# A change to a kernel

A Trainium2 kernel in Tile for eight cores. Each change is traced through the code before it is run; then its result is given, and at the end why.

## The inputs

From the reference program:

~~~python
D_MODEL = 1024
BATCH = 1
SEQ = 256
DEPTH = 2
GRID_W = 64
MIX_W = D_MODEL
EPS = 1e-6
D_RNN = MIX_W
RNN_BLOCKS = 4
RNN_BW = D_RNN // RNN_BLOCKS
CONV_A_W = 4
CONV_A_LEFT = 2
LRU_C = 8.0
N_HEADS = 8
N_KV = 2
HEAD_DIM = MIX_W // N_HEADS
GROUP = N_HEADS // N_KV
ROPE_THETA = 10000.0
Q_BLOCK = 128
D_CONV = MIX_W
CONV_C_W = 3
CONV_C_LEFT = 1
N_BRANCH = 3
IN_SIZES = (D_RNN, D_RNN,
            N_HEADS * HEAD_DIM, N_KV * HEAD_DIM, N_KV * HEAD_DIM, N_HEADS * HEAD_DIM,
            D_CONV, D_CONV, D_CONV, D_CONV,
            N_BRANCH * D_MODEL)
N_IN = sum(IN_SIZES)
kernel_name = "hybrid_rglru_gqa_shortconv_encoder"
_drawn_inputs = setup_float32
def setup_float32(seed: int = 0) -> dict:
    key = jax.random.key(0)
    ks = jax.random.split(key, 20)
    f32 = jnp.float32
    nrm = lambda k, shp, s: jax.random.normal(k, shp, f32) * s
    a8 = jax.random.uniform(ks[12], (DEPTH, 2, D_RNN), f32, minval=0.9, maxval=0.999)
    a = a8 ** (1.0 / LRU_C)
    lam = jnp.log(a) - jnp.log1p(-a)
    return {
        "x": nrm(ks[0], (BATCH, SEQ, D_MODEL), 1.0),
        "c": nrm(ks[1], (BATCH, D_MODEL), 1.0),
        "w_ada": nrm(ks[2], (DEPTH, D_MODEL, 3 * D_MODEL), 0.5 * D_MODEL ** -0.5),
        "b_ada": nrm(ks[3], (DEPTH, 3 * D_MODEL), 0.01),
        "norm_g": 1.0 + nrm(ks[4], (DEPTH, D_MODEL), 0.02),
        "w_in": nrm(ks[5], (DEPTH, D_MODEL, N_IN), D_MODEL ** -0.5),
        "conv_a_w": nrm(ks[6], (DEPTH, CONV_A_W, D_RNN), CONV_A_W ** -0.5),
        "conv_a_b": nrm(ks[7], (DEPTH, D_RNN), 0.01),
        "w_rg": nrm(ks[8], (DEPTH, 2, RNN_BLOCKS, RNN_BW, RNN_BW), RNN_BW ** -0.5),
        "b_rg": nrm(ks[9], (DEPTH, 2, D_RNN), 0.01),
        "w_ig": nrm(ks[10], (DEPTH, 2, RNN_BLOCKS, RNN_BW, RNN_BW), RNN_BW ** -0.5),
        "b_ig": nrm(ks[11], (DEPTH, 2, D_RNN), 0.01),
        "lru_lam": lam,
        "q_norm_g": 1.0 + nrm(ks[13], (DEPTH, HEAD_DIM), 0.02),
        "k_norm_g": 1.0 + nrm(ks[14], (DEPTH, HEAD_DIM), 0.02),
        "conv_c_w": nrm(ks[15], (DEPTH, CONV_C_W, D_CONV), CONV_C_W ** -0.5),
        "w_branch": nrm(ks[16], (DEPTH, N_BRANCH, MIX_W, D_MODEL), MIX_W ** -0.5),
        "w_out": nrm(ks[17], (DEPTH, D_MODEL, D_MODEL), D_MODEL ** -0.5),
    }
def setup_float32(seed=0):
    import zlib
    import numpy as np
    out = dict(_drawn_inputs(seed))
    spreads = {}
    factors = {'conv_a_b': 3.445, 'b_rg': 51.629, 'b_ig': 8.0, 'q_norm_g': 8.0, 'k_norm_g': 8.0}
    for name, (base, spread) in spreads.items():
        noise = np.random.default_rng([zlib.crc32(name.encode()), seed]).standard_normal(out[name].shape)
        drawn = base * np.exp(spread * noise) if base else spread * noise
        out[name] = __import__('jax').numpy.asarray(drawn.astype(out[name].dtype))
    for name, factor in factors.items():
        out[name] = (out[name] * factor).astype(out[name].dtype)
    return out
def setup_inputs():
    return {k: jnp.asarray(v).astype(jnp.bfloat16) for k, v in setup_float32(0).items()}
~~~

## The kernel

This version passes the check below.

~~~python
import numpy as np
from concourse import mybir
import concourse.bass as bass
BF = mybir.dt.bfloat16
F32 = mybir.dt.float32
ALU = mybir.AluOpType
AF = mybir.ActivationFunctionType
AX = mybir.AxisListType
S, D, L = 256, 1024, 2
EPS = 1e-6
ALL8 = ("core_a", "core_b", "hbm")
GROUPS = [list(range(8))]
OFF = {"xa": 0, "ga": 1024, "q": 2048, "k": 3072, "v": 3328, "gb": 3584, "xc": 4608,
       "bc": 5632, "cc": 6656, "gc": 7680, "m0": 8704, "m1": 9728, "m2": 10752}
def input_shard_spec():
    return {
        "w_ada": (None, None, ALL8),
        "b_ada": (None, ALL8),
        "conv_a_w": (None, None, ("core_a", "core_b")),
        "conv_a_b": (None, ("core_a", "core_b")),
        "w_rg": (None, None, ("core_a", "core_b"), None, "hbm"),
        "w_ig": (None, None, ("core_a", "core_b"), None, "hbm"),
        "b_rg": (None, None, ALL8),
        "b_ig": (None, None, ALL8),
        "lru_lam": (None, None, ALL8),
        "conv_c_w": (None, None, ALL8),
        "w_branch": (None, None, None, ALL8),
        "w_out": (None, None, ALL8),
    }
def rope_tables():
    half = 64
    inv = 10000.0 ** (-np.arange(0, half, 2, dtype=np.float32) / half)
    s = np.arange(S)
    ar = (s // 64).astype(np.float32)[:, None] * inv
    ac = (s % 64).astype(np.float32)[:, None] * inv
    cos = np.concatenate([np.cos(ar), np.cos(ar), np.cos(ac), np.cos(ac)], axis=1)
    sin = np.concatenate([np.sin(ar), -np.sin(ar), np.sin(ac), -np.sin(ac)], axis=1)
    return np.stack([cos, sin]).astype(np.float32)
PA = {"bada": (0, 6), "ng": (6, 16)}
PB = {}
_n = 0
for _nm, _c in (("caw", 16), ("cab", 4), ("brg", 4), ("big", 4), ("lam", 4), ("ccw", 6)):
    PB[_nm] = (_n, _c)
    _n += _c
NPA, NPB = 22, _n
DEPTH = 2
def ins_of(i):
    return getattr(i, "ins", i)
def kernel(tc, ins, outs):
    nc = tc.nc
    out = outs[0]
    from contextlib import ExitStack
    with ExitStack() as es:
        P = es.enter_context(tc.sbuf_pool(name="persist", bufs=1))
        W = es.enter_context(tc.sbuf_pool(name="work", bufs=1))
        W2 = es.enter_context(tc.sbuf_pool(name="work2", bufs=2))
        PM = es.enter_context(tc.psum_pool(name="pmm", bufs=8))
        pid_sp = nc.sync.partition_id()
        pid_dve = nc.vector.partition_id()
        pid_pool = nc.gpsimd.partition_id()
        def bank(nm, dt=F32):
            return PM.tile([128, 512 if dt == F32 else 1024], dt, name=nm, tag="mm")
        def rsqrt(y, x, shape):
            I32 = mybir.dt.int32
            t = W2.tile(shape, F32, name="nt%d" % shape[1])
            nc.vector.tensor_scalar(y.bitcast(I32), x.bitcast(I32), -0.5, float(0x5F3759DF), ALU.mult, ALU.add)
            for _ in range(2):
                nc.vector.tensor_tensor(t[:], y, y, ALU.mult)
                nc.vector.scalar_tensor_tensor(t[:], t[:], -0.5, x, ALU.mult, ALU.mult)
                nc.vector.scalar_tensor_tensor(y, t[:], 1.5, y, ALU.add, ALU.mult)
        xn = P.tile([128, 2, 1024], BF, name="xn")
        nc.scalar.dma_start(out=xn[:], in_=ins["x"][0].rearrange("(b p) d -> p b d", p=128))
        ct = P.tile([128, 8], BF, name="ct")
        nc.sync.dma_start(out=ct[:], in_=ins["c"][0].rearrange("(p k) -> p k", k=8))
        ident_d = nc.inline_tensor(np.eye(128, dtype=np.float32), name="ident_f")
        ident_f = P.tile([128, 128], F32, name="ident_f_sb")
        nc.sync.dma_start(out=ident_f[:], in_=ident_d[:])
        wada = []
        for l in range(L):
            wada.append(P.tile([128, 8, 384], BF, name=f"wada{l}"))
        for h in range(2):
            nc.sync.dma_start(out=wada[0][:, 4 * h:4 * h + 4], in_=ins["w_ada"][0].rearrange("(p k) c -> p k c", k=8)[:, 4 * h:4 * h + 4])
        prow = {0: P.tile([NPA, 128], BF, name="prowA"), 1: P.tile([NPB, 128], BF, name="prowB")}
        def prl(nm, ap, eng=None):
            g, T = (0, PA) if nm in PA else (1, PB)
            o, c = T[nm]
            (eng or nc.sync).dma_start(out=prow[g][o:o + c, :], in_=ap)
        prl("bada", ins["b_ada"].rearrange("l (j p) -> (l j) p", p=128), nc.scalar)
        prl("ng", ins["norm_g"].rearrange("l (k p) -> (l k) p", p=128), nc.scalar)
        rope_d = nc.inline_tensor(rope_tables(), name="rope")
        rope = P.tile([128, 2, 2, 128], F32, name="rope_sb")
        gqk = P.tile([128, 2, 2, 128], BF, name="gqk")
        GRP = ("xc", "cc", "gc", "bc", "gb", "ga", "m2", "m0", "m1")
        WT = []
        wq = []
        def wload(out, in_, l):
            d = nc.sync.dma_start(out=out, in_=in_)
            wq.append(d)
            if l == 1 and len(wq) > DEPTH:
                tc.add_manual_dep(ins_of(d), ins_of(wq[-1 - DEPTH]).name, mybir.DependencyInfo(mybir.DependencyClass.Sync, mybir.DependencyReason.DATA), reason="throttle")
        for l in range(L):
            wr = ins["w_in"][l].rearrange("(k p) c -> p k c", p=128)
            w = {}
            w["xa"] = P.tile([128, 8, 256], BF, name=f"wxa{l}")
            w["qkv"] = P.tile([128, 8, 384], BF, name=f"wqkv{l}")
            for g in GRP:
                w[g] = P.tile([128, 8, 128], BF, name=f"w{g}{l}")
            w["rg"] = P.tile([128, 2, 2, 128], BF, name=f"wrg{l}")
            w["ig"] = P.tile([128, 2, 2, 128], BF, name=f"wig{l}")
            w["br"] = P.tile([128, 3, 8, 128], BF, name=f"wbr{l}")
            w["out"] = P.tile([128, 8, 128], BF, name=f"wout{l}")
            WT.append(w)
            wload(out=w["xa"][:], in_=wr[:, :, bass.ds((pid_sp // 2) * 256, 256)], l=l)
            wload(out=w["qkv"][:, :, 0:128], in_=wr[:, :, bass.ds(OFF["q"] + pid_sp * 128, 128)], l=l)
            if l == 0:
                prl("caw", ins["conv_a_w"].rearrange("l t (j p) -> (l t j) p", p=128))
                prl("cab", ins["conv_a_b"].rearrange("l (j p) -> (l j) p", p=128))
                prl("brg", ins["b_rg"].rearrange("l r p -> (l r) p"))
                prl("big", ins["b_ig"].rearrange("l r p -> (l r) p"))
                prl("lam", ins["lru_lam"].rearrange("l r p -> (l r) p"))
                prl("ccw", ins["conv_c_w"].rearrange("l t p -> (l t) p"))
            wload(out=w["qkv"][:, :, 128:256], in_=wr[:, :, bass.ds(OFF["k"] + (pid_sp // 4) * 128, 128)], l=l)
            wload(out=w["qkv"][:, :, 256:384], in_=wr[:, :, bass.ds(OFF["v"] + (pid_sp // 4) * 128, 128)], l=l)
            if l == 0:
                nc.sync.dma_start(out=rope[:], in_=rope_d[:].rearrange("t (b p) d -> p t b d", p=128))
                nc.sync.dma_start(out=gqk[:, :, 0], in_=ins["q_norm_g"][:, :].partition_broadcast(128))
                nc.sync.dma_start(out=gqk[:, :, 1], in_=ins["k_norm_g"][:, :].partition_broadcast(128))
            for r in range(2):
                wload(out=w["rg"][:, r], in_=ins["w_rg"][l, r, 0].rearrange("(j p) c -> p j c", p=128), l=l)
            for r in range(2):
                wload(out=w["ig"][:, r], in_=ins["w_ig"][l, r, 0].rearrange("(j p) c -> p j c", p=128), l=l)
            for g in GRP:
                wload(out=w[g][:], in_=wr[:, :, bass.ds(OFF[g] + pid_sp * 128, 128)], l=l)
            for b in (2, 1, 0):
                wload(out=w["br"][:, b], in_=ins["w_branch"][l, b].rearrange("(p k) c -> p k c", k=8), l=l)
            wload(out=w["out"][:], in_=ins["w_out"][l].rearrange("(p k) c -> p k c", k=8), l=l)
            if l == 0:
                wload(out=wada[1][:], in_=ins["w_ada"][1].rearrange("(p k) c -> p k c", k=8), l=1)
        GB = {nm: P.tile([128, 8, S], BF, name="g_" + nm) for nm in ("yc", "ya", "yb", "mg")}
        MALL = [P.tile([128, 8, 3], F32, name=f"mall{l}") for l in range(L)]
        SG = P.tile([128, 8, 2], F32, name="sg")
        HT1 = P.tile([128, 8, S], BF, name="hT1")
        FIN = [P.tile([128, 1024], BF, name=f"fin{b}") for b in range(2)]
        cur = {}
        def open_block(bufs, n):
            cur["cm"] = tc.collective(replica_groups=GROUPS, shared_outs=[b[:] for b in bufs], sems=n)
            cur["cc"] = cur["cm"].__enter__()
        def close_block():
            cur["cm"].__exit__(None, None, None)
        def bcast(i, dst, src, pat):
            cc = cur["cc"]
            cc.remote_dma_broadcast_einops(dst[:], src, remote_sem=cc.sems[i], repeat=pat, sizes=({"b": 8} if "(a b)" in pat else None))
            cc.wait_inc(cc.sems[i], 16, acquire=[dst[:]])
            return dst
        NL = mybir.EngineType
        open_block([MALL[0], GB["yc"], GB["ya"], GB["yb"], GB["mg"], MALL[1], SG, HT1], 8)
        es1 = ExitStack()
        es1.enter_context(tc.manual_schedule(engines={NL.PE, NL.Activation, NL.DVE}))
        ident = P.tile([128, 128], BF, name="ident")
        nc.vector.tensor_copy(ident[:], ident_f[:])
        ones = P.tile([128, 128], BF, name="ones")
        nc.vector.memset(ones[:], 1.0)
        onesf = P.tile([128, 128], F32, name="onesf")
        nc.gpsimd.memset(onesf[:], 1.0)
        xap = P.tile([128, 2, S + 4], BF, name="xap")
        nc.gpsimd.memset(xap[:], 0.0)
        vcp = P.tile([128, S + 2], BF, name="vcp")
        nc.gpsimd.memset(vcp[:], 0.0)
        warm = P.tile([128, 1], F32, name="warm")
        nc.scalar.activation(warm[:], onesf[:, 0:1], AF.Tanh)
        ss = W.tile([128, 2], F32, name="ss")
        scr = W.tile([128, 2, 1024], BF, name="scr", tag="big")
        nc.scalar.activation(scr[:, 0], xn[:, 0], AF.Square, accum_out=ss[:, 0:1])
        nc.vector.scalar_tensor_tensor(scr[:, 1], xn[:, 1], 1.0, xn[:, 1], ALU.mult, ALU.mult, accum_out=ss[:, 1:2])
        def hilo_diag(rs, nm):
            hi = W.tile([128, 2], BF, name="hi" + nm)
            hif = W.tile([128, 2], F32, name="hif" + nm)
            lof = W.tile([128, 2], F32, name="lof" + nm)
            dg = W.tile([128, 2, 2, 128], BF, name="dg" + nm)
            nc.vector.tensor_copy(hi[:], rs)
            nc.vector.tensor_copy(hif[:], hi[:])
            nc.vector.tensor_tensor(lof[:], rs, hif[:], ALU.subtract)
            for b in range(2):
                nc.vector.tensor_scalar(dg[:, b, 0], ident[:], hif[:, b:b + 1], None, ALU.mult)
                nc.vector.tensor_scalar(dg[:, b, 1], ident[:], lof[:, b:b + 1], None, ALU.mult)
            return dg
        ptA = P.tile([128, NPA], F32, name="ptA")
        ppA = bank("ppA", BF)
        nc.tensor.transpose(ppA[:, 0:NPA], prow[0][:], ident[0:NPA, 0:NPA])
        nc.vector.tensor_copy(ptA[:], ppA[:, 0:NPA])
        G1, SH, HG, OWN = {}, {}, {}, {}
        def mods_a(l):
            mp = bank(f"modp{l}")
            for j in range(3):
                for k in range(8):
                    nc.tensor.matmul(mp[:, j:j + 1], lhsT=wada[l][:, k, j * 128:(j + 1) * 128], rhs=ct[:, k:k + 1],
                                     start=(k == 0), stop=(k == 7))
            ms = P.tile([128, 3], F32, name=f"mods{l}")
            nc.vector.tensor_tensor(ms[:], mp[:, 0:3], ptA[:, 3 * l:3 * l + 3], ALU.add)
            bcast(0 if l == 0 else 5, MALL[l], ms[:], "R p f -> S p R f")
        def mods_b(l):
            mf = MALL[l][:].rearrange("p r f -> p (r f)")
            g1 = P.tile([128, 8], F32, name=f"g1_{l}")
            nc.vector.scalar_tensor_tensor(g1[:], mf[:, 8:16], 1.0, ptA[:, 6 + 8 * l:14 + 8 * l], ALU.add, ALU.mult)
            hg = P.tile([128, 1], F32, name=f"hg_{l}")
            nc.vector.tensor_scalar(hg[:], mf[:, bass.ds(16 + pid_dve, 1)], 0.5, None, ALU.mult)
            own = P.tile([128, 2], F32, name=f"own_{l}")
            nc.vector.tensor_copy(own[:, 0:1], g1[:, bass.ds(pid_dve, 1)])
            nc.vector.tensor_copy(own[:, 1:2], mf[:, bass.ds(pid_dve, 1)])
            G1[l], SH[l], HG[l], OWN[l] = g1, mf[:, 0:8], hg, own
        ms_ = W.tile([128, 2], F32, name="ms_")
        nc.vector.tensor_scalar(ms_[:], ss[:], 1.0 / D, EPS, ALU.mult, ALU.add)
        rs = W.tile([128, 2], F32, name="rs")
        rsqrt(rs[:], ms_[:], [128, 2])
        mods_a(0)
        dg0 = hilo_diag(rs[:], "0")
        ptB = P.tile([128, NPB], F32, name="ptB")
        def col(nm, i):
            o, _ = PB[nm]
            return ptB[:, o + i:o + i + 1]
        hb = P.tile([128, 8], F32, name="hb")
        lc1 = P.tile([128, 4], F32, name="lc1")
        dga = [P.tile([128, 2, 4, 128], BF, name=f"dga{l}") for l in range(L)]
        dgc = [P.tile([128, 3, 128], BF, name=f"dgc{l}") for l in range(L)]
        ctab = [P.tile([128, 2, 2, 128], F32, name=f"ctab{l}") for l in range(L)]
        stab = [P.tile([128, 2, 2, 128], F32, name=f"stab{l}") for l in range(L)]
        def params_b():
            ppB = bank("ppB", BF)
            nc.tensor.transpose(ppB[:, 0:NPB], prow[1][:], ident[0:NPB, 0:NPB])
            nc.vector.tensor_copy(ptB[:], ppB[:, 0:NPB])
            o, _ = PB["brg"]
            nc.vector.tensor_scalar(hb[:], ptB[:, o:o + 8], 0.5, None, ALU.mult)
        sp = P.tile([128, 4, 4], F32, name="sp")
        def softplus_a():
            o, c = PB["lam"]
            lam = ptB[:, o:o + c]
            nc.vector.scalar_tensor_tensor(sp[:, 0, :], lam, -1.0, lam, ALU.mult, ALU.min)
            nc.vector.tensor_scalar(sp[:, 3, :], lam, -1.0, 0.0, ALU.mult, ALU.max)
            nc.scalar.activation(sp[:, 1, :], sp[:, 0, :], AF.Exp)
            nc.scalar.activation(sp[:, 2, :], sp[:, 1, :], AF.Ln, bias=1.0)
            nc.scalar.activation(warm[:], onesf[:, 0:1], AF.Tanh)
        def softplus_b():
            nc.vector.tensor_tensor(sp[:, 3, :], sp[:, 3, :], sp[:, 2, :], ALU.add)
            nc.vector.tensor_scalar(lc1[:], sp[:, 3, :], -4.0, None, ALU.mult)
        def diags(l):
            for j in range(2):
                for t in range(4):
                    nc.vector.tensor_scalar(dga[l][:, j, t], ident[:], col("caw", l * 8 + t * 2 + j), None, ALU.mult)
            for t in range(3):
                nc.vector.tensor_scalar(dgc[l][:, t], ident[:], col("ccw", l * 3 + t), None, ALU.mult)
        def tables(l):
            for b in range(2):
                for t in range(2):
                    nc.gpsimd.tensor_tensor(ctab[l][:, b, t], rope[:, 0, b], gqk[:, l, t], ALU.mult)
                    nc.gpsimd.tensor_tensor(stab[l][:, b, t], rope[:, 1, b], gqk[:, l, t], ALU.mult)
        hT = P.tile([128, 8, S], BF, name="hT0")
        tps = []
        for k2 in range(4):
            tp = bank("tpx")
            tpv = tp[:].rearrange("p (k s) -> p k s", k=2)
            tps.append(tpv)
            for kk in range(2):
                k = 2 * k2 + kk
                for b in range(2):
                    for hl in range(2):
                        nc.tensor.matmul(tpv[:, kk, b * 128:(b + 1) * 128], lhsT=xn[:, b, k * 128:(k + 1) * 128], rhs=dg0[:, b, hl],
                                         start=(hl == 0), stop=(hl == 1))
        mods_b(0)
        for k2 in range(4):
            tpv = tps[k2]
            k = 2 * k2
            nc.vector.tensor_scalar(hT[:, k], tpv[:, 0], G1[0][:, k:k + 1], SH[0][:, k:k + 1], ALU.mult, ALU.add)
            nc.scalar.activation(hT[:, k + 1], tpv[:, 1], AF.Identity, scale=G1[0][:, k + 1:k + 2], bias=SH[0][:, k + 1:k + 2])
        params_b()
        diags(0)
        tables(0)
        es1.close()
        AB = "R (a b) f -> S (R a) b f"
        isq = float(128 ** -0.5)
        xT = None
        xown = P.tile([128, 2, 128], BF, name="xown")
        nc.vector.tensor_copy(xown[:], xn[:, :, bass.ds(pid_dve * 128, 128)])
        def warm_pe(n):
            ps = bank("warmp")
            for _ in range(n):
                nc.tensor.matmul(ps[:, 0:S], lhsT=ident[:], rhs=dga[0][:, 0, 0:2].rearrange("p t c -> p (t c)"), start=True, stop=True)
        for l in range(L):
            if l == 1:
                open_block([GB["yc"], GB["ya"], GB["yb"], GB["mg"]] + FIN, 6)
            bi = 1 if l == 0 else 0
            w = WT[l]
            es2 = ExitStack()
            es2.enter_context(tc.manual_schedule(engines={NL.PE, NL.Activation, NL.DVE}))
            def proj(wt, sl=slice(0, 128), nm="pj"):
                ps = bank(nm)
                for k in range(8):
                    nc.tensor.matmul(ps[:, 0:S], lhsT=wt[:, k, sl], rhs=hT[:, k], start=(k == 0), stop=(k == 7))
                return ps[:, 0:S]
            ua = W.tile([128, 2, S], BF, name="ua")
            def conv_a(j):
                ps = bank("cvp")
                for t in range(4):
                    nc.tensor.matmul(ps[:, 0:S], lhsT=dga[l][:, j, t], rhs=xap[:, j, t:t + S], start=(t == 0), stop=(t == 3))
                return ps[:, 0:S]
            def qkv(b):
                ps = bank("qkvp")
                for k in range(8):
                    nc.tensor.matmul(ps[:, 0:384], lhsT=hT[:, k, b * 128:(b + 1) * 128], rhs=w["qkv"][:, k], start=(k == 0), stop=(k == 7))
                return ps
            rt = W.tile([128, 2, S], F32, name="rt")
            it = W.tile([128, 2, S], F32, name="it")
            def gate_mm(gi):
                ps = bank("gp")
                for r in range(2):
                    for j in range(2):
                        nc.tensor.matmul(ps[:, r * S:(r + 1) * S], lhsT=w[("rg", "ig")[gi]][:, r, j], rhs=ua[:, j], start=(j == 0), stop=(j == 1))
                return ps
            def gate_act(gi, ps):
                for r in range(2):
                    nc.scalar.activation((rt, it)[gi][:, r], ps[:, r * S:(r + 1) * S], AF.Tanh, scale=0.5,
                                         bias=hb[:, gi * 4 + l * 2 + r:gi * 4 + l * 2 + r + 1])
            a = W.tile([128, 2, S], F32, name="a")
            th = W.tile([128, 2, S], F32, name="th")
            den = W.tile([128, 2, S], F32, name="den")
            u = W.tile([128, 2, S], F32, name="u")
            hsc = W.tile([128, 2, S], F32, name="hsc")
            hs = W.tile([128, S], F32, name="hs")
            sq = W.tile([128, 4], F32, name="sq")
            vs = W.tile([128, 2, 128], BF, name="vs")
            qkr = W.tile([128, 2, 2, 128], F32, name="qkr")
            M1 = [W.tile([128, 256], F32, name=f"m1{b}") for b in range(2)]
            M2 = [W.tile([128, 256], F32, name=f"m2{b}") for b in range(2)]
            def sumsq(b, ps):
                for t in range(2):
                    scr2 = W2.tile([128, 128], BF, name="scr2")
                    nc.scalar.activation(scr2[:], ps[:, t * 128:(t + 1) * 128], AF.Square, accum_out=sq[:, 2 * t + b:2 * t + b + 1])
            def rope_mul(b, ps, which):
                m, tab = ((M1[b], ctab[l]), (M2[b], stab[l]))[which]
                nc.vector.tensor_tensor(m[:], ps[:, 0:256], tab[:, b].rearrange("p t d -> p (t d)"), ALU.mult)
            def rope_add(b):
                v4 = lambda ap: ap.rearrange("p (g o f) -> p g o f", o=2, f=32)
                nc.vector.tensor_tensor(v4(qkr[:, b].rearrange("p t d -> p (t d)")), v4(M1[b][:]), v4(M2[b][:])[:, :, ::-1], ALU.add)
            def silu_act(ps, nm):
                t = W.tile([128, S], F32, name=f"st_{nm}")
                nc.scalar.activation(t[:], ps, AF.Tanh, scale=0.5)
                return t
            def silu_mul(t, ps, nm):
                m = W.tile([128, S], F32, name=f"sm_{nm}")
                nc.vector.scalar_tensor_tensor(m[:], t[:], 1.0, ps, ALU.add, ALU.mult)
                return m
            ps = proj(w["xa"], slice(0, 128))
            nc.scalar.activation(xap[:, 0, 2:2 + S], ps, AF.Copy)
            if l == 0:
                softplus_a()
            ps = proj(w["xa"], slice(128, 256))
            nc.vector.tensor_copy(xap[:, 1, 2:2 + S], ps)
            qp0 = qkv(0)
            c0 = conv_a(0)
            c1_ = conv_a(1)
            nc.scalar.activation(ua[:, 0], c0, AF.Identity, bias=col("cab", l * 2))
            rope_mul(0, qp0, 0)
            nc.vector.tensor_scalar(ua[:, 1], c1_, col("cab", l * 2 + 1), None, ALU.add)
            qp1 = qkv(1)
            rope_mul(0, qp0, 1)
            sumsq(0, qp0)
            rope_add(0)
            if l == 0:
                softplus_b()
            gr = gate_mm(0)
            gi_ = gate_mm(1)
            gate_act(0, gr)
            rope_mul(1, qp1, 0)
            rope_mul(1, qp1, 1)
            rope_add(1)
            def lru_exp(r):
                c1 = lc1[:, l * 2 + r:l * 2 + r + 1]
                nc.scalar.activation(a[:, r], rt[:, r], AF.Exp, scale=c1, bias=c1)
                nc.scalar.activation(th[:, r], rt[:, r], AF.Tanh, scale=c1, bias=c1)
                nc.gpsimd.tensor_tensor(den[:, r], a[:, r], a[:, r], ALU.mult)
            lru_exp(0)
            sumsq(1, qp1)
            lru_exp(1)
            gate_act(1, gi_)
            rq = W.tile([128, 4], F32, name="rq")
            nc.vector.tensor_scalar(sq[:], sq[:], 1.0 / 128, EPS, ALU.mult, ALU.add)
            rsqrt(rq[:], sq[:], [128, 4])
            dk = W.tile([128, 2, 128], F32, name="dk")
            for b in range(2):
                nc.vector.tensor_scalar(dk[:, b], ident_f[:], rq[:, 2 + b:3 + b], None, ALU.mult)
            nq = W.tile([128, 2], F32, name="nq")
            nc.vector.tensor_scalar(nq[:], rq[:, 0:2], isq, None, ALU.mult)
            for r in range(2):
                nc.vector.scalar_tensor_tensor(den[:, r], den[:, r], 1.0, th[:, r], ALU.add, ALU.mult)
            uown = ua[:, bass.ds(pid_pool % 2, 1), :].rearrange("p o s -> p (o s)")
            for r in range(2):
                nc.gpsimd.tensor_tensor(u[:, r], it[:, r], uown, ALU.mult)
                nc.gpsimd.tensor_tensor(u[:, r], u[:, r], uown, ALU.add)
            xcs = W.tile([128, S], BF, name="xcs")
            bcs = W.tile([128, S], BF, name="bcs")
            ps = proj(w["xc"])
            nc.vector.tensor_copy(xcs[:], ps)
            ps = proj(w["cc"])
            nc.vector.tensor_tensor(vcp[:, 1:1 + S], ps, xcs[:], ALU.mult)
            tq = bank("tq")
            tqv = tq[:].rearrange("p (t s) -> p t s", t=2)
            for b in range(2):
                nc.tensor.transpose(tqv[:, 0, b * 128:(b + 1) * 128], qkr[:, b, 0], ident_f[:])
            gcp = proj(w["gc"])
            for b in range(2):
                nc.tensor.matmul(tqv[:, 1, b * 128:(b + 1) * 128], lhsT=qkr[:, b, 1], rhs=dk[:, b], start=True, stop=True)
            tc_ = silu_act(gcp, "c")
            qkT = W.tile([128, 2, S], F32, name="qkT")
            nc.vector.tensor_copy(qkT[:], tqv)
            nc.scalar.activation(den[:], den[:], AF.Sqrt, scale=-0.25)
            bcp = proj(w["bc"])
            nc.scalar.activation(bcs[:], bcp, AF.Copy)
            nc.scalar.activation(vs[:, 0], qp0[:, 256:384], AF.Copy)
            nc.scalar.activation(vs[:, 1], qp1[:, 256:384], AF.Copy)
            sc = bank("sc")
            scv = sc[:].rearrange("p (b s) -> p b s", b=2)
            for b in range(2):
                nc.tensor.matmul(scv[:, b], lhsT=qkT[:, 0, b * 128:(b + 1) * 128], rhs=qkT[:, 1], start=True, stop=True)
            cp = bank("ccp")
            for t in range(3):
                nc.tensor.matmul(cp[:, 0:S], lhsT=dgc[l][:, t], rhs=vcp[:, t:t + S], start=(t == 0), stop=(t == 2))
            mc = silu_mul(tc_, gcp, "c")
            gbp = proj(w["gb"])
            mx = W.tile([128, 2], F32, name="mx")
            nc.vector.tensor_reduce(mx[:], scv, AX.X, ALU.max)
            nc.vector.scalar_tensor_tensor(mx[:], mx[:], -1.0, nq[:], ALU.mult, ALU.mult)
            pe = W.tile([128, 2, S], F32, name="pe")
            pn = W.tile([128, 2, S], BF, name="pn")
            sm = W.tile([128, 2], F32, name="sm")
            for b in range(2):
                nc.scalar.activation(pe[:, b], scv[:, b], AF.Exp, scale=nq[:, b:b + 1], bias=mx[:, b:b + 1], accum_out=sm[:, b:b + 1])
            nc.vector.tensor_tensor(u[:, 0], u[:, 0], den[:, 0], ALU.mult)
            nc.vector.tensor_tensor_scan(hsc[:, 0], a[:, 0], u[:, 0], 0.0, ALU.mult, ALU.add)
            nc.vector.tensor_tensor(u[:, 1], u[:, 1], den[:, 1], ALU.mult)
            nc.vector.tensor_tensor_scan(hsc[:, 1, ::-1], a[:, 1, ::-1], u[:, 1, ::-1], 0.0, ALU.mult, ALU.add)
            nc.vector.tensor_tensor(mc[:], mc[:], bcs[:], ALU.mult)
            yc = W.tile([128, S], BF, name="yc")
            nc.vector.scalar_tensor_tensor(yc[:], cp[:, 0:S], 0.5, mc[:], ALU.mult, ALU.mult)
            yall = {}
            yall[2] = bcast(bi, GB["yc"], yc[:], AB)
            gap = proj(w["ga"])
            tb_ = silu_act(gbp, "b")
            ta_ = silu_act(gap, "a")
            nc.vector.reciprocal(sm[:], sm[:])
            for b in range(2):
                nc.vector.tensor_scalar(pn[:, b], pe[:, b], sm[:, b:b + 1], None, ALU.mult)
            tpp = bank("tpp", BF)
            tppv = tpp[:, 0:512].rearrange("p (j s) -> p j s", j=2)
            for j in range(2):
                for b in range(2):
                    nc.tensor.transpose(tppv[:, j, b * 128:(b + 1) * 128], pn[:, b, j * 128:(j + 1) * 128], ident[:])
            pT = W.tile([128, 2, S], BF, name="pT")
            nc.scalar.activation(pT[:], tppv, AF.Copy)
            nc.vector.tensor_tensor(hs[:], hsc[:, 0], hsc[:, 1], ALU.add)
            ma = silu_mul(ta_, gap, "a")
            ya = W.tile([128, S], BF, name="ya")
            nc.vector.scalar_tensor_tensor(ya[:], hs[:], 0.5, ma[:], ALU.mult, ALU.mult)
            yall[0] = bcast(bi + 1, GB["ya"], ya[:], AB)
            mt = {}
            def mgate(b):
                ps = proj(w[f"m{b}"])
                mt[b] = W.tile([128, S], F32, name=f"mt{b}")
                nc.scalar.activation(mt[b][:], ps, AF.Tanh, scale=0.5)
            mgate(2)
            op = bank("op")
            for j in range(2):
                nc.tensor.matmul(op[:, 0:S], lhsT=vs[:, j], rhs=pT[:, j], start=(j == 0), stop=(j == 1))
            mb = silu_mul(tb_, gbp, "b")
            yb = W.tile([128, S], BF, name="yb")
            nc.vector.scalar_tensor_tensor(yb[:], op[:, 0:S], 0.5, mb[:], ALU.mult, ALU.mult)
            yall[1] = bcast(bi + 2, GB["yb"], yb[:], AB)
            mgate(0)
            mgate(1)
            if l == 0:
                xT = P.tile([128, S], F32, name="xT0")
                tpo = bank("tpo", BF)
                for b in range(2):
                    nc.tensor.transpose(tpo[:, b * 128:(b + 1) * 128], xown[:, b], ident[:])
                nc.vector.tensor_copy(xT[:], tpo[:, 0:S])
            mg = W.tile([128, S], BF, name="mg")
            acc = None
            for b in (2, 0, 1):
                ps = bank("pbp")
                for k in range(8):
                    nc.tensor.matmul(ps[:, 0:S], lhsT=w["br"][:, b, k], rhs=yall[b][:, k], start=(k == 0), stop=(k == 7))
                t = W.tile([128, S], F32, name=f"pg{b}")
                nc.vector.scalar_tensor_tensor(t[:], mt[b][:], 1.0, ps[:, 0:S], ALU.add, ALU.mult)
                if acc is None:
                    acc = t
                else:
                    dst = mg if b == 1 else W.tile([128, S], F32, name="pgs")
                    nc.vector.tensor_tensor(dst[:], acc[:], t[:], ALU.add)
                    acc = dst
            mall_ = bcast(bi + 3, GB["mg"], mg[:], AB)
            if l == 0:
                mods_a(1)
                warm_pe(14)
                ps = bank("wop")
                for k in range(8):
                    nc.tensor.matmul(ps[:, 0:S], lhsT=w["out"][:, k], rhs=mall_[:, k], start=(k == 0), stop=(k == 7))
                xT1 = P.tile([128, S], F32, name="xT1")
                nc.vector.scalar_tensor_tensor(xT1[:], ps[:, 0:S], HG[l][:], xT[:], ALU.mult, ALU.add)
                xT = xT1
                sqx = W.tile([128, S], F32, name="sqx")
                nc.vector.tensor_tensor(sqx[:], xT1[:], xT1[:], ALU.mult)
                sp2 = bank("sp2")
                for b in range(2):
                    nc.tensor.matmul(sp2[:, b:b + 1], lhsT=sqx[:, b * 128:(b + 1) * 128], rhs=onesf[:, 0:1], start=True, stop=True)
                pay = W.tile([128, 2], F32, name="pay")
                nc.vector.tensor_copy(pay[:], sp2[:, 0:2])
                sg = bcast(6, SG, pay[:], "R p f -> S p R f")
                mods_b(1)
                warm_pe(24)
                ssr = W.tile([128, 2], F32, name="ssr")
                nc.vector.tensor_reduce(ssr[:], sg[:].rearrange("p r b -> p b r"), AX.X, ALU.add)
                ms1 = W.tile([128, 2], F32, name="ms1")
                nc.vector.tensor_scalar(ms1[:], ssr[:], 1.0 / D, EPS, ALU.mult, ALU.add)
                rs1 = W.tile([128, 2], F32, name="rs1")
                rsqrt(rs1[:], ms1[:], [128, 2])
                rp = bank("rp")
                dr = W.tile([128, 2, 128], F32, name="dr")
                for b in range(2):
                    nc.vector.tensor_scalar(dr[:, b], ident_f[:], rs1[:, b:b + 1], None, ALU.mult)
                    nc.tensor.matmul(rp[:, b * 128:(b + 1) * 128], lhsT=onesf[:], rhs=dr[:, b], start=True, stop=True)
                xg1 = W.tile([128, S], F32, name="xg1")
                nc.vector.tensor_tensor(xg1[:], xT1[:], rp[:, 0:S], ALU.mult)
                hown = W.tile([128, S], BF, name="hown")
                nc.vector.tensor_scalar(hown[:], xg1[:], OWN[1][:, 0:1], OWN[1][:, 1:2], ALU.mult, ALU.add)
                hT = bcast(7, HT1, hown[:], "R p f -> S p R f")
                tables(1)
                diags(1)
                x1n = P.tile([128, S], F32, name="x1n")
                tpo = bank("tpo1")
                for b in range(2):
                    nc.tensor.transpose(tpo[:, b * 128:(b + 1) * 128], xT[:, b * 128:(b + 1) * 128], ident_f[:])
                nc.vector.tensor_copy(x1n[:], tpo[:, 0:S])
                dh = W.tile([128, 128], F32, name="dh")
                nc.vector.tensor_scalar(dh[:], ident_f[:], HG[1][:], None, ALU.mult)
                hgp = bank("hgp")
                nc.tensor.matmul(hgp[:, 0:128], lhsT=onesf[:], rhs=dh[:], start=True, stop=True)
                hgB = P.tile([128, 128], F32, name="hgB")
                nc.vector.tensor_copy(hgB[:], hgp[:, 0:128])
                warm_pe(16)
                close_block()
            else:
                warm_pe(14)
                xf = W.tile([128, 2, 128], F32, name="xf")
                xo = W.tile([128, 2, 128], BF, name="xo")
                for b in range(2):
                    ps = bank("wop")
                    for k in range(8):
                        nc.tensor.matmul(ps[:, b * 128:(b + 1) * 128], lhsT=mall_[:, k, b * 128:(b + 1) * 128], rhs=w["out"][:, k], start=(k == 0), stop=(k == 7))
                    nc.vector.tensor_tensor(xf[:, b], ps[:, b * 128:(b + 1) * 128], hgB[:], ALU.mult)
                    nc.vector.tensor_tensor(xo[:, b], xf[:, b], x1n[:, b * 128:(b + 1) * 128], ALU.add)
                    bcast(4 + b, FIN[b], xo[:, b], "R p d -> S p (R d)")
                    nc.sync.dma_start(out=out[0, b * 128:(b + 1) * 128], in_=FIN[b][:])
                close_block()
            es2.close()
~~~

## The check

Each version is built for the chip and then run in the instruction-level simulator with its race detector on. The run must end, and the outputs must be finite and agree with the reference within bounds. A version can fail by a data race, a semaphore race, a deadlock, NaN or inf, wrong values, a read of memory that it has not written, or a refusal by the build. The simulator fills memory that was never written with NaN and refuses most reads of bytes that still belong to an earlier tile. Tile gives a tile its slot at its first write; tiles of one tag take their slots in the order in which the code first writes them, while other ready work may be reordered; a deadlock over slots is found when the kernel is built. The race detector takes semaphore waits and drains, with what follows from them, as order. Queue order serves between TensorE's matmuls and transposes, except in the row-tile case below; on another engine it does not order a compute instruction's write after an earlier compute instruction's read, whatever the distance. It also counts as data races, when nothing orders them, two engines on one PSUM bank and 32-partition quadrant, reads included; two matmuls from different row tiles of one tiling mode into one bank and quadrant; and two Pool instructions in which different Q7 cores both read or both write the same 16 partitions, the cores being counted from each operand's start partition. A wait on an engine's compute instruction covers its earlier compute instructions. Most reads of SBUF or PSUM bytes last written under another tensor's name are refused, padding included.

## Change 1, to the kernel above

~~~diff
--- before.py
+++ after.py
@@ -43,7 +43,6 @@
     PB[_nm] = (_n, _c)
     _n += _c
 NPA, NPB = 22, _n
-DEPTH = 2
 def ins_of(i):
     return getattr(i, "ins", i)
 def kernel(tc, ins, outs):
@@ -56,7 +55,6 @@
         W2 = es.enter_context(tc.sbuf_pool(name="work2", bufs=2))
         PM = es.enter_context(tc.psum_pool(name="pmm", bufs=8))
         pid_sp = nc.sync.partition_id()
-        pid_dve = nc.vector.partition_id()
         pid_pool = nc.gpsimd.partition_id()
         def bank(nm, dt=F32):
             return PM.tile([128, 512 if dt == F32 else 1024], dt, name=nm, tag="mm")
@@ -92,12 +90,15 @@
         gqk = P.tile([128, 2, 2, 128], BF, name="gqk")
         GRP = ("xc", "cc", "gc", "bc", "gb", "ga", "m2", "m0", "m1")
         WT = []
-        wq = []
-        def wload(out, in_, l):
+        gated = []
+        def wload(out, in_, l, after=None):
             d = nc.sync.dma_start(out=out, in_=in_)
-            wq.append(d)
-            if l == 1 and len(wq) > DEPTH:
-                tc.add_manual_dep(ins_of(d), ins_of(wq[-1 - DEPTH]).name, mybir.DependencyInfo(mybir.DependencyClass.Sync, mybir.DependencyReason.DATA), reason="throttle")
+            if after is not None and l == 1:
+                gated.append((d, after))
+        def release(name, ins):
+            for d, after in gated:
+                if after == name:
+                    tc.add_manual_dep(ins_of(d), ins_of(ins).name, mybir.DependencyInfo(mybir.DependencyClass.Sync, mybir.DependencyReason.DATA), reason="exchange first")
         for l in range(L):
             wr = ins["w_in"][l].rearrange("(k p) c -> p k c", p=128)
             w = {}
@@ -110,8 +111,8 @@
             w["br"] = P.tile([128, 3, 8, 128], BF, name=f"wbr{l}")
             w["out"] = P.tile([128, 8, 128], BF, name=f"wout{l}")
             WT.append(w)
-            wload(out=w["xa"][:], in_=wr[:, :, bass.ds((pid_sp // 2) * 256, 256)], l=l)
-            wload(out=w["qkv"][:, :, 0:128], in_=wr[:, :, bass.ds(OFF["q"] + pid_sp * 128, 128)], l=l)
+            wload(out=w["xa"][:], in_=wr[:, :, bass.ds((pid_sp // 2) * 256, 256)], l=l, after="yb")
+            wload(out=w["qkv"][:, :, 0:128], in_=wr[:, :, bass.ds(OFF["q"] + pid_sp * 128, 128)], l=l, after="yb")
             if l == 0:
                 prl("caw", ins["conv_a_w"].rearrange("l t (j p) -> (l t j) p", p=128))
                 prl("cab", ins["conv_a_b"].rearrange("l (j p) -> (l j) p", p=128))
@@ -119,23 +120,23 @@
                 prl("big", ins["b_ig"].rearrange("l r p -> (l r) p"))
                 prl("lam", ins["lru_lam"].rearrange("l r p -> (l r) p"))
                 prl("ccw", ins["conv_c_w"].rearrange("l t p -> (l t) p"))
-            wload(out=w["qkv"][:, :, 128:256], in_=wr[:, :, bass.ds(OFF["k"] + (pid_sp // 4) * 128, 128)], l=l)
-            wload(out=w["qkv"][:, :, 256:384], in_=wr[:, :, bass.ds(OFF["v"] + (pid_sp // 4) * 128, 128)], l=l)
+            wload(out=w["qkv"][:, :, 128:256], in_=wr[:, :, bass.ds(OFF["k"] + (pid_sp // 4) * 128, 128)], l=l, after="mg")
+            wload(out=w["qkv"][:, :, 256:384], in_=wr[:, :, bass.ds(OFF["v"] + (pid_sp // 4) * 128, 128)], l=l, after="mg")
             if l == 0:
                 nc.sync.dma_start(out=rope[:], in_=rope_d[:].rearrange("t (b p) d -> p t b d", p=128))
                 nc.sync.dma_start(out=gqk[:, :, 0], in_=ins["q_norm_g"][:, :].partition_broadcast(128))
                 nc.sync.dma_start(out=gqk[:, :, 1], in_=ins["k_norm_g"][:, :].partition_broadcast(128))
             for r in range(2):
-                wload(out=w["rg"][:, r], in_=ins["w_rg"][l, r, 0].rearrange("(j p) c -> p j c", p=128), l=l)
+                wload(out=w["rg"][:, r], in_=ins["w_rg"][l, r, 0].rearrange("(j p) c -> p j c", p=128), l=l, after="sg")
             for r in range(2):
-                wload(out=w["ig"][:, r], in_=ins["w_ig"][l, r, 0].rearrange("(j p) c -> p j c", p=128), l=l)
+                wload(out=w["ig"][:, r], in_=ins["w_ig"][l, r, 0].rearrange("(j p) c -> p j c", p=128), l=l, after="sg")
             for g in GRP:
-                wload(out=w[g][:], in_=wr[:, :, bass.ds(OFF[g] + pid_sp * 128, 128)], l=l)
-            for b in (2, 1, 0):
-                wload(out=w["br"][:, b], in_=ins["w_branch"][l, b].rearrange("(p k) c -> p k c", k=8), l=l)
-            wload(out=w["out"][:], in_=ins["w_out"][l].rearrange("(p k) c -> p k c", k=8), l=l)
-            if l == 0:
-                wload(out=wada[1][:], in_=ins["w_ada"][1].rearrange("(p k) c -> p k c", k=8), l=1)
+                wload(out=w[g][:], in_=wr[:, :, bass.ds(OFF[g] + pid_sp * 128, 128)], l=l, after="sg" if g in ("xc", "cc") else "hT")
+            for b in (2, 0, 1):
+                wload(out=w["br"][:, b], in_=ins["w_branch"][l, b].rearrange("(p k) c -> p k c", k=8), l=l, after="hT")
+                if l == 0 and b == 2:
+                    wload(out=wada[1][:], in_=ins["w_ada"][1].rearrange("(p k) c -> p k c", k=8), l=0)
+            wload(out=w["out"][:], in_=ins["w_out"][l].rearrange("(p k) c -> p k c", k=8), l=l, after="hT")
         GB = {nm: P.tile([128, 8, S], BF, name="g_" + nm) for nm in ("yc", "ya", "yb", "mg")}
         MALL = [P.tile([128, 8, 3], F32, name=f"mall{l}") for l in range(L)]
         SG = P.tile([128, 8, 2], F32, name="sg")
@@ -156,6 +157,7 @@
         open_block([MALL[0], GB["yc"], GB["ya"], GB["yb"], GB["mg"], MALL[1], SG, HT1], 8)
         es1 = ExitStack()
         es1.enter_context(tc.manual_schedule(engines={NL.PE, NL.Activation, NL.DVE}))
+        pid_dve = nc.vector.partition_id()
         ident = P.tile([128, 128], BF, name="ident")
         nc.vector.tensor_copy(ident[:], ident_f[:])
         ones = P.tile([128, 128], BF, name="ones")
@@ -238,7 +240,6 @@
             nc.vector.tensor_scalar(sp[:, 3, :], lam, -1.0, 0.0, ALU.mult, ALU.max)
             nc.scalar.activation(sp[:, 1, :], sp[:, 0, :], AF.Exp)
             nc.scalar.activation(sp[:, 2, :], sp[:, 1, :], AF.Ln, bias=1.0)
-            nc.scalar.activation(warm[:], onesf[:, 0:1], AF.Tanh)
         def softplus_b():
             nc.vector.tensor_tensor(sp[:, 3, :], sp[:, 3, :], sp[:, 2, :], ALU.add)
             nc.vector.tensor_scalar(lc1[:], sp[:, 3, :], -4.0, None, ALU.mult)
@@ -366,56 +367,52 @@
             rope_add(0)
             if l == 0:
                 softplus_b()
+                nc.scalar.activation(warm[:], onesf[:, 0:1], AF.Tanh)
             gr = gate_mm(0)
             gi_ = gate_mm(1)
             gate_act(0, gr)
             rope_mul(1, qp1, 0)
             rope_mul(1, qp1, 1)
             rope_add(1)
+            nc.vector.tensor_copy(vs[:, 0], qp0[:, 256:384])
+            nc.vector.tensor_copy(vs[:, 1], qp1[:, 256:384])
             def lru_exp(r):
                 c1 = lc1[:, l * 2 + r:l * 2 + r + 1]
                 nc.scalar.activation(a[:, r], rt[:, r], AF.Exp, scale=c1, bias=c1)
                 nc.scalar.activation(th[:, r], rt[:, r], AF.Tanh, scale=c1, bias=c1)
                 nc.gpsimd.tensor_tensor(den[:, r], a[:, r], a[:, r], ALU.mult)
+            sumsq(1, qp1)
             lru_exp(0)
-            sumsq(1, qp1)
             lru_exp(1)
             gate_act(1, gi_)
             rq = W.tile([128, 4], F32, name="rq")
-            nc.vector.tensor_scalar(sq[:], sq[:], 1.0 / 128, EPS, ALU.mult, ALU.add)
-            rsqrt(rq[:], sq[:], [128, 4])
             dk = W.tile([128, 2, 128], F32, name="dk")
-            for b in range(2):
-                nc.vector.tensor_scalar(dk[:, b], ident_f[:], rq[:, 2 + b:3 + b], None, ALU.mult)
             nq = W.tile([128, 2], F32, name="nq")
-            nc.vector.tensor_scalar(nq[:], rq[:, 0:2], isq, None, ALU.mult)
-            for r in range(2):
-                nc.vector.scalar_tensor_tensor(den[:, r], den[:, r], 1.0, th[:, r], ALU.add, ALU.mult)
+            def newton_steps():
+                nc.vector.tensor_scalar(sq[:], sq[:], 1.0 / 128, EPS, ALU.mult, ALU.add)
+                rsqrt(rq[:], sq[:], [128, 4])
+                for b in range(2):
+                    nc.vector.tensor_scalar(dk[:, b], ident_f[:], rq[:, 2 + b:3 + b], None, ALU.mult)
+                nc.vector.tensor_scalar(nq[:], rq[:, 0:2], isq, None, ALU.mult)
             uown = ua[:, bass.ds(pid_pool % 2, 1), :].rearrange("p o s -> p (o s)")
             for r in range(2):
                 nc.gpsimd.tensor_tensor(u[:, r], it[:, r], uown, ALU.mult)
                 nc.gpsimd.tensor_tensor(u[:, r], u[:, r], uown, ALU.add)
             xcs = W.tile([128, S], BF, name="xcs")
             bcs = W.tile([128, S], BF, name="bcs")
-            ps = proj(w["xc"])
-            nc.vector.tensor_copy(xcs[:], ps)
-            ps = proj(w["cc"])
-            nc.vector.tensor_tensor(vcp[:, 1:1 + S], ps, xcs[:], ALU.mult)
-            tq = bank("tq")
-            tqv = tq[:].rearrange("p (t s) -> p t s", t=2)
-            for b in range(2):
-                nc.tensor.transpose(tqv[:, 0, b * 128:(b + 1) * 128], qkr[:, b, 0], ident_f[:])
+            qkT = W.tile([128, 2, S], F32, name="qkT")
+            xcp = proj(w["xc"])
+            tq = [bank("tq"), bank("tk")]
+            for b in range(2):
+                nc.tensor.transpose(tq[0][:, b * 128:(b + 1) * 128], qkr[:, b, 0], ident_f[:])
+            ccp = proj(w["cc"])
             gcp = proj(w["gc"])
-            for b in range(2):
-                nc.tensor.matmul(tqv[:, 1, b * 128:(b + 1) * 128], lhsT=qkr[:, b, 1], rhs=dk[:, b], start=True, stop=True)
             tc_ = silu_act(gcp, "c")
-            qkT = W.tile([128, 2, S], F32, name="qkT")
-            nc.vector.tensor_copy(qkT[:], tqv)
+            for b in range(2):
+                nc.tensor.matmul(tq[1][:, b * 128:(b + 1) * 128], lhsT=qkr[:, b, 1], rhs=dk[:, b], start=True, stop=True)
+            bcp = proj(w["bc"])
             nc.scalar.activation(den[:], den[:], AF.Sqrt, scale=-0.25)
-            bcp = proj(w["bc"])
-            nc.scalar.activation(bcs[:], bcp, AF.Copy)
-            nc.scalar.activation(vs[:, 0], qp0[:, 256:384], AF.Copy)
-            nc.scalar.activation(vs[:, 1], qp1[:, 256:384], AF.Copy)
+            nc.scalar.activation(warm[:], onesf[:, 0:1], AF.Tanh)
             sc = bank("sc")
             scv = sc[:].rearrange("p (b s) -> p b s", b=2)
             for b in range(2):
@@ -423,8 +420,16 @@
             cp = bank("ccp")
             for t in range(3):
                 nc.tensor.matmul(cp[:, 0:S], lhsT=dgc[l][:, t], rhs=vcp[:, t:t + S], start=(t == 0), stop=(t == 2))
+            gbp = proj(w["gb"])
+            gap = proj(w["ga"])
+            nc.vector.tensor_copy(xcs[:], xcp)
+            nc.vector.tensor_tensor(vcp[:, 1:1 + S], ccp, xcs[:], ALU.mult)
+            newton_steps()
+            nc.vector.tensor_copy(qkT[:, 0], tq[0][:, 0:S])
+            for r in range(2):
+                nc.vector.scalar_tensor_tensor(den[:, r], den[:, r], 1.0, th[:, r], ALU.add, ALU.mult)
+            nc.vector.tensor_copy(qkT[:, 1], tq[1][:, 0:S])
             mc = silu_mul(tc_, gcp, "c")
-            gbp = proj(w["gb"])
             mx = W.tile([128, 2], F32, name="mx")
             nc.vector.tensor_reduce(mx[:], scv, AX.X, ALU.max)
             nc.vector.scalar_tensor_tensor(mx[:], mx[:], -1.0, nq[:], ALU.mult, ALU.mult)
@@ -433,6 +438,9 @@
             sm = W.tile([128, 2], F32, name="sm")
             for b in range(2):
                 nc.scalar.activation(pe[:, b], scv[:, b], AF.Exp, scale=nq[:, b:b + 1], bias=mx[:, b:b + 1], accum_out=sm[:, b:b + 1])
+            nc.scalar.activation(bcs[:], bcp, AF.Copy)
+            tb_ = silu_act(gbp, "b")
+            ta_ = silu_act(gap, "a")
             nc.vector.tensor_tensor(u[:, 0], u[:, 0], den[:, 0], ALU.mult)
             nc.vector.tensor_tensor_scan(hsc[:, 0], a[:, 0], u[:, 0], 0.0, ALU.mult, ALU.add)
             nc.vector.tensor_tensor(u[:, 1], u[:, 1], den[:, 1], ALU.mult)
@@ -442,9 +450,6 @@
             nc.vector.scalar_tensor_tensor(yc[:], cp[:, 0:S], 0.5, mc[:], ALU.mult, ALU.mult)
             yall = {}
             yall[2] = bcast(bi, GB["yc"], yc[:], AB)
-            gap = proj(w["ga"])
-            tb_ = silu_act(gbp, "b")
-            ta_ = silu_act(gap, "a")
             nc.vector.reciprocal(sm[:], sm[:])
             for b in range(2):
                 nc.vector.tensor_scalar(pn[:, b], pe[:, b], sm[:, b:b + 1], None, ALU.mult)
@@ -471,7 +476,9 @@
                 nc.tensor.matmul(op[:, 0:S], lhsT=vs[:, j], rhs=pT[:, j], start=(j == 0), stop=(j == 1))
             mb = silu_mul(tb_, gbp, "b")
             yb = W.tile([128, S], BF, name="yb")
-            nc.vector.scalar_tensor_tensor(yb[:], op[:, 0:S], 0.5, mb[:], ALU.mult, ALU.mult)
+            yb_i = nc.vector.scalar_tensor_tensor(yb[:], op[:, 0:S], 0.5, mb[:], ALU.mult, ALU.mult)
+            if l == 0:
+                release("yb", yb_i)
             yall[1] = bcast(bi + 2, GB["yb"], yb[:], AB)
             mgate(0)
             mgate(1)
@@ -493,8 +500,10 @@
                     acc = t
                 else:
                     dst = mg if b == 1 else W.tile([128, S], F32, name="pgs")
-                    nc.vector.tensor_tensor(dst[:], acc[:], t[:], ALU.add)
+                    mg_i = nc.vector.tensor_tensor(dst[:], acc[:], t[:], ALU.add)
                     acc = dst
+            if l == 0:
+                release("mg", mg_i)
             mall_ = bcast(bi + 3, GB["mg"], mg[:], AB)
             if l == 0:
                 mods_a(1)
@@ -511,7 +520,7 @@
                 for b in range(2):
                     nc.tensor.matmul(sp2[:, b:b + 1], lhsT=sqx[:, b * 128:(b + 1) * 128], rhs=onesf[:, 0:1], start=True, stop=True)
                 pay = W.tile([128, 2], F32, name="pay")
-                nc.vector.tensor_copy(pay[:], sp2[:, 0:2])
+                release("sg", nc.vector.tensor_copy(pay[:], sp2[:, 0:2]))
                 sg = bcast(6, SG, pay[:], "R p f -> S p R f")
                 mods_b(1)
                 warm_pe(24)
@@ -529,7 +538,7 @@
                 xg1 = W.tile([128, S], F32, name="xg1")
                 nc.vector.tensor_tensor(xg1[:], xT1[:], rp[:, 0:S], ALU.mult)
                 hown = W.tile([128, S], BF, name="hown")
-                nc.vector.tensor_scalar(hown[:], xg1[:], OWN[1][:, 0:1], OWN[1][:, 1:2], ALU.mult, ALU.add)
+                release("hT", nc.vector.tensor_scalar(hown[:], xg1[:], OWN[1][:, 0:1], OWN[1][:, 1:2], ALU.mult, ALU.add))
                 hT = bcast(7, HT1, hown[:], "R p f -> S p R f")
                 tables(1)
                 diags(1)
~~~

### Trace

1. Inventory, in the diff's order.
 - `DEPTH`, `wq` and the throttle go; `gated` and `release` hang layer 1 weight loads on later DVE instructions.
 - `pid_dve` is now read inside the first manual schedule.
 - Loads are tagged "yb", "mg", "sg", "hT"; the branch order becomes (2, 0, 1); `wada[1]` is loaded ungated inside layer 0.
 - The warm Tanh moves from `softplus_a` to after `softplus_b`.
 - The `vs` copies move to DVE; `sumsq(1)` precedes `lru_exp(0)`.
 - `rq`, `dk`, `nq` are filled by a function `newton_steps`, called later.
 - `tq` becomes two banks, "tq" and "tk"; `xcp`, `ccp`, `bcp`, `gbp`, `gap` are projected in a run.
 - The `xcs`, `vcp`, `qkT` and `den` DVE writes move below the `gap` projection; `bcs`, `tb_`, `ta_` move after the Exp.
 - `release` is called on `yb_i`, `mg_i`, the `pay` copy and the `hown` write.

2. Do the gated loads close a cycle? `tc.add_manual_dep(ins_of(d), ins_of(ins).name, ...)` has the same argument order as before: the load waits for the named instruction. `yb_i` in layer 0 needs only WT[0], GB and work tiles. `mg_i` is the last value of the loop (2, 0, 1), the add for b=1, which writes `mg`. The `pay` copy needs `w["out"]` of layer 0, and `hown` needs `OWN[1]`, hence `mods_a(1)`, hence `wada[1]`. That load is called with `l=0` and no `after`, so it is ungated. WT[1] is first read in layer 1, after `hT = bcast(7, ...)`. No gated load feeds its own gate. Which queue the broadcasts use is not printed; SP is outside the manually scheduled engines, so no printed line pins it in written order.

3. `pid_dve` has its first use in `mods_b(0)`, written after its new place. The value exists before it is read.

4. Warm Tanh after `softplus_b`: it writes `warm`, a ScalarE output that no later line reads. Its input `onesf` was set by a memset. Harmless.

5. `vs` on DVE: `nc.vector.tensor_copy(vs[:, 0], qp0[:, 256:384])` is PSUM fp32 to SBUF bf16, legal on VectorE. `sumsq(1, qp1)` on ScalarE reads the same bank as the `vs[:, 1]` copy; Tile puts same-bank accesses of two engines in order. The sole reader of `vs`, the `op` matmul, is later.

6. Now the order of the middle section. PE, Activation and DVE are under `tc.manual_schedule`, and Tile's dependencies are taken from accesses in traced order. The calls for l = 0, as Python runs them:
 - `dk = W.tile([128, 2, 128], F32, name="dk")`: only a tile call.
 - `def newton_steps():` is a definition; its body does not run here.
 - `qkT = W.tile(...)`: only a tile call.
 - `xcp`, two transposes into `tq[0]`, `ccp`, `gcp`, `tc_`.
 - `nc.tensor.matmul(tq[1][:, b * 128:(b + 1) * 128], lhsT=qkr[:, b, 1], rhs=dk[:, b], ...)` for b=0, 1.
 - `bcp`; Sqrt on `den`; warm Tanh.
 - `sc` matmuls with `lhsT=qkT[:, 0, ...]`, `rhs=qkT[:, 1]`.
 - `cp` matmuls reading `vcp[:, t:t + S]`.
 - `gbp`, `gap`.
 - `xcs` copy, `vcp` write, `newton_steps()`, `qkT[:, 0]`, `den` stt, `qkT[:, 1]`.

7. Who writes `dk` before the matmul reads it? The only writer is `nc.vector.tensor_scalar(dk[:, b], ident_f[:], rq[:, 2 + b:3 + b], ...)` inside `newton_steps`, whose only call is after `gap = proj(w["ga"])`. At b=0, l=0 the matmul reads `dk[:, 0]`, 128 fp32 per partition, with no earlier write under that name. Tracking from traced order can give the matmul no read-after-write edge; it makes the later write wait for the read instead. The first access of `dk` is therefore a read, and the tile has not even been given a slot. Could another engine's order rescue it? No: a dependency from a later-traced DVE write back to an earlier-traced PE read is not formed by any printed line.

8. `qkT` is the same. Its writers `nc.vector.tensor_copy(qkT[:, 0], tq[0][:, 0:S])` and `qkT[:, 1]` both follow the `scv` matmuls. At l=0 there is no earlier write, so the score matmul also reads memory never written.

9. `den`: Pool has written a squared. `nc.scalar.activation(den[:], den[:], AF.Sqrt, scale=-0.25)` now precedes the `(den + 1) * th` step. The argument is -0.25·a², negative for a near 1, so the square root gets a negative input where before (a²+1)·th with negative th made it positive. This would give NaN or garbage. It comes after the `dk` matmul in traced order; ScalarE may reach it without waiting for PE beyond `tc_`, since `den` depends on ACT and Pool only.

10. `vcp`: at l=0 `cp` reads the zeros of `nc.gpsimd.memset(vcp[:], 0.0)`, finite but wrong, and layer 1 convolves layer 0's product. `xcs` itself is still written just before its reader, so it is sound.

11. Do PSUM slots run out before any of that? Eight slots: after the gates, `xcp`, `tq[0]`, `ccp`, `gcp`, `tk`, `bcp`, `sc`, `cp` can all be live. `gbp` needs a ninth and takes the slot of `xcp`, freed by the `xcs` copy, whose input is ready. `gap` takes the next one freed: `ccp` by the `vcp` product, which waits only for the `cp` matmuls, earlier on PE, or `tq[0]` by the `qkT` copy, which waits for the `sc` matmuls, also earlier. `qp0`, `qp1` are freed by `vs` and `sumsq`. No cycle appears, unless the builder itself stalls on a tile with no slot; that behaviour is not printed.

12. The new operands are legal: matmuls into separate banks "tq" and "tk", fp32 outputs, DVE reads with at most one PSUM tensor each (`vcp` product: `ccp` in PSUM, `xcs` in SBUF).

13. Weighing. The reads of `dk` and `qkT` before any write are certain on every schedule, found either when the slotless tile is read in the build or when the simulator meets it. The negative square root gives NaN and could be reported first if ScalarE ran ahead, but the use of an unwritten tile ends a run, or a build, outright. The stale `vcp` would be wrong values only afterwards. The forecast is a read of memory never written, at the `dk` matmul.

Verdict before the run: it reads memory that it has not written, or goes out of bounds (chance of passing: 2 in 100).

### Result

The version read memory that it had not written, or went out of bounds.

~~~text
concourse.bass_interp.WorkerFailure: Worker process crashed during simulation: 1 (exit code 1), 2 (exit code 1), 3 (exit code 1), 4 (exit code 1), 5 (exit code 1), 6 (exit code 1), 7 (exit code 1), 8 (exit code 1)
Worker 1 raised RuntimeError: Attempt to read data for sbuf tensor dk_498 (id: 110) accessed memory that's uninitialized
(The other workers' errors are in this exception's `raised`, and on stderr.)
~~~

## Trying a fix

Step 7 found this fault: `dk_498` (id: 110) in worker 1's message is the `dk` tile of that step, and workers 1 to 8 all crashed. The same slip at `qkT`, `den` and `vcp`, found in steps 8 to 10, is mended with it.

~~~diff
--- before.py
+++ after.py
@@ -409,6 +409,13 @@
             gcp = proj(w["gc"])
             tc_ = silu_act(gcp, "c")
+            nc.vector.tensor_copy(xcs[:], xcp)
+            nc.vector.tensor_tensor(vcp[:, 1:1 + S], ccp, xcs[:], ALU.mult)
+            newton_steps()
+            nc.vector.tensor_copy(qkT[:, 0], tq[0][:, 0:S])
+            for r in range(2):
+                nc.vector.scalar_tensor_tensor(den[:, r], den[:, r], 1.0, th[:, r], ALU.add, ALU.mult)
             for b in range(2):
                 nc.tensor.matmul(tq[1][:, b * 128:(b + 1) * 128], lhsT=qkr[:, b, 1], rhs=dk[:, b], start=True, stop=True)
+            nc.vector.tensor_copy(qkT[:, 1], tq[1][:, 0:S])
             bcp = proj(w["bc"])
             nc.scalar.activation(den[:], den[:], AF.Sqrt, scale=-0.25)
@@ -423,11 +430,4 @@
             gbp = proj(w["gb"])
             gap = proj(w["ga"])
-            nc.vector.tensor_copy(xcs[:], xcp)
-            nc.vector.tensor_tensor(vcp[:, 1:1 + S], ccp, xcs[:], ALU.mult)
-            newton_steps()
-            nc.vector.tensor_copy(qkT[:, 0], tq[0][:, 0:S])
-            for r in range(2):
-                nc.vector.scalar_tensor_tensor(den[:, r], den[:, r], 1.0, th[:, r], ALU.add, ALU.mult)
-            nc.vector.tensor_copy(qkT[:, 1], tq[1][:, 0:S])
             mc = silu_mul(tc_, gcp, "c")
             mx = W.tile([128, 2], F32, name="mx")
~~~

Every write of `dk`, `qkT`, `vcp` and `den` is now traced before its reader, while the changed order within each engine stays. The sources `xcp`, `ccp`, `tq[0]` and `tq[1]` are produced before their copies, so no cycle forms, and the banks they hold are freed before `gap`, which leaves at most six live there. The remaining risk is a fault in the gated loads or the broadcasts that the early crash hid. Chance of passing: 88 in 100.

The patched version passed the check.

The pass confirms that tracing the writes before their readers cures the fault; the patched version was not run on a chip. The count of six before the run leaves out the bank `gi_`: nothing printed makes PE wait for `gate_act(1, gi_)` before `gap`, so seven can be live there, still within the eight slots. Each engine keeps the change's own order, and the added waits are the reads' own. On PE the `bc`, `gb` and `ga` projections stand behind matmuls that now wait for `newton_steps`. The moves for `qkT`, `den` and `vcp` were not tested alone.

## Why change 1 failed

The deciding rule is that Tile takes dependencies from accesses in traced order, so a write traced after a read is placed behind it; the rule is Tile's, and a `def` traces nothing until its call. Before the change these writes stood inline above their readers. A chip would be harmed too: the matmul would scale k by whatever bytes SBUF holds (not run).

The trace in hindsight. The forecast was right, and by the real cause, which step 7 found.

Two steps are loose. Step 2 says that `yb_i` needs only WT[0], GB and work tiles; it reads no GB tile, and through `hT`, `ctab` and `stab` it also rests on persistent tiles and on ungated loads such as `wada[0]`. None of these is a gated load, so its conclusion stands. Step 11 says the `vcp` product "waits only for the `cp` matmuls"; it also reads `ccp` and `xcs`, so it waits for that projection and the `xcs` copy as well. The slot argument still holds.

The result settles the doubts of steps 11 and 13: the build accepted the kernel, with no slot deadlock or refusal of an unwritten tile, and the simulator stopped at the read of an unwritten tile before any NaN report. Step 2's gated loads, resting on an unprinted broadcast queue, are unchanged in the patched version, which passed. Steps 8, 9 and 10 named further faults in `qkT`, `den` and `vcp`; the patched version has none of them, though no run showed them apart.

To carry over. When writes are moved into a local function or gathered below a run of other instructions, find for each input of each instruction the call that writes it, and check that this call is traced before the read.
